# A change to a kernel

A Trainium2 kernel in Tile. Each change is traced through the code before it is run; then its result is given, and at the end why.

## The inputs

From the reference program:

~~~python
D_MODEL = 1024
BATCH = 1
SEQ = 1024
DEPTH = 1
DEC_BATCH = 1
DEC_SEQ = 32
PAST_LEN = 1024
CHUNK = 64
Q_BLOCK = 128
N_HEADS_A = D_MODEL // 256
HEAD_DIM_A = 64
V_DIM_A = 2 * HEAD_DIM_A
QK_WIDTH = N_HEADS_A * 2 * HEAD_DIM_A
WIDTH_A = N_HEADS_A * V_DIM_A
WIDTH_B = D_MODEL - WIDTH_A
A_COLS = 2 * QK_WIDTH + WIDTH_A
IN_COLS = A_COLS + 2 * WIDTH_B
CONV_WIDTH = 31
CONV_PAD = CONV_WIDTH - 1
D_FF = 4 * D_MODEL
N_BUCKETS = 32
MAX_DISTANCE = 128
EPS = 1e-6
NEG_INF = -1e30
kernel_name = 'hymba_diffattn_conformer_stream_step'
_drawn_inputs = setup_inputs
def setup_inputs(seed: int = 0) -> dict:
    key = jax.random.key(seed)
    ks = jax.random.split(key, 24)
    n = jax.random.normal
    f = jnp.float32
    H = N_HEADS_A
    return {
        'x_prompt': n(ks[0], (BATCH, SEQ, D_MODEL), f),
        'x_sample': n(ks[1], (DEC_BATCH, DEC_SEQ, D_MODEL), f),
        'cache_k': n(ks[2], (DEPTH, DEC_BATCH, PAST_LEN, H, 2 * HEAD_DIM_A), f),
        'cache_v': n(ks[3], (DEPTH, DEC_BATCH, PAST_LEN, H, V_DIM_A), f),
        'state_conv': 0.5 * n(ks[4], (DEPTH, DEC_BATCH, CONV_PAD, WIDTH_B), f),
        'rel_bias': 0.5 * n(ks[5], (N_BUCKETS, H), f),
        'ln1_g': 1.0 + 0.05 * n(ks[6], (DEPTH, D_MODEL), f),
        'w_in': n(ks[7], (DEPTH, D_MODEL, IN_COLS), f) * D_MODEL ** -0.5,
        'lambda_q1': 0.1 * n(ks[8], (DEPTH, HEAD_DIM_A), f),
        'lambda_k1': 0.1 * n(ks[9], (DEPTH, HEAD_DIM_A), f),
        'lambda_q2': 0.1 * n(ks[10], (DEPTH, HEAD_DIM_A), f),
        'lambda_k2': 0.1 * n(ks[11], (DEPTH, HEAD_DIM_A), f),
        'subln_g': 1.0 + 0.05 * n(ks[12], (DEPTH, V_DIM_A), f),
        'w_dw': n(ks[13], (DEPTH, CONV_WIDTH, WIDTH_B), f) * CONV_WIDTH ** -0.5,
        'b_dw': 0.02 * n(ks[14], (DEPTH, WIDTH_B), f),
        'conv_ln_g': 1.0 + 0.05 * n(ks[15], (DEPTH, WIDTH_B), f),
        'conv_ln_b': 0.02 * n(ks[16], (DEPTH, WIDTH_B), f),
        'w_out': n(ks[17], (DEPTH, WIDTH_A + WIDTH_B, D_MODEL), f) * (WIDTH_A + WIDTH_B) ** -0.5,
        'ln2_g': 1.0 + 0.05 * n(ks[18], (DEPTH, D_MODEL), f),
        'w_up': n(ks[19], (DEPTH, D_MODEL, D_FF), f) * D_MODEL ** -0.5,
        'w_down': n(ks[20], (DEPTH, D_FF, D_MODEL), f) * D_FF ** -0.5,
        'ln_f_g': 1.0 + 0.05 * n(ks[21], (D_MODEL,), f),
    }
def setup_inputs(seed=0):
    import zlib
    import numpy as np
    out = dict(_drawn_inputs(seed))
    spreads = {}
    factors = {'lambda_k1': 8.0, 'lambda_q2': 8.0, 'b_dw': 4.026, 'conv_ln_b': 7.218}
    for name, (base, spread) in spreads.items():
        noise = np.random.default_rng([zlib.crc32(name.encode()), seed]).standard_normal(out[name].shape)
        drawn = base * np.exp(spread * noise) if base else spread * noise
        out[name] = __import__('jax').numpy.asarray(drawn.astype(out[name].dtype))
    for name, factor in factors.items():
        out[name] = (out[name] * factor).astype(out[name].dtype)
    return out
~~~

## The kernel

This version passes the check below. Parts that the changes do not touch are left out, as marked.

~~~python
from collections import deque
from contextlib import ExitStack
import concourse.bass as bass
import concourse.tile as tile
from concourse import mybir
from concourse._compat import with_exitstack
F32 = mybir.dt.float32
F32R = mybir.dt.float32r
AF = mybir.ActivationFunctionType
ALU = mybir.AluOpType
AX = mybir.AxisListType
P = 128
D = 1024
KC = D // P
NT = 1024
NS = 32
TOK = NT + NS
H = 4
HD = 64
VD = 128
WB = 512
DFF = 4096
CW = 31
PAD = CW - 1
EPS = 1e-6
BIG = 1e30
LAM_INIT = 0.2
GRP = ((0, 384), (384, 384), (768, 288))
TT = [(P * j, P, j // 3, P * (j % 3)) for j in range(8)] + [(NT, NS, 2, 256)]
ORDER, ATT_RATE, CONV_OFF, TAIL_RATE = "a0bc1d23", 4, 3000, 4
OUT_OFF, LN_RATE, LN_AT, TL = 1000, 6, 17, True
C_ID, C_SC, C_M, C_CUT, C_J, C_OH, C_SS, C_END = 0, 128, 192, 194, 0, 128, 512, 640
@with_exitstack
def hybrid_step(ctx: ExitStack, tc: tile.TileContext, t):
    nc = tc.nc
    PS = bass.MemoryType.PSUM
    cp = ctx.enter_context(tc.tile_pool(name="cp", bufs=1))
    act = ctx.enter_context(tc.tile_pool(name="act", bufs=1))
    bigp = ctx.enter_context(tc.tile_pool(name="bigp", bufs=8))
    psS = ctx.enter_context(tc.tile_pool(name="psS", bufs=2, space=PS))
    psM = ctx.enter_context(tc.tile_pool(name="psM", bufs=2, space=PS))
    psT = ctx.enter_context(tc.tile_pool(name="psT", bufs=2, space=PS))
    dram = ctx.enter_context(tc.tile_pool(name="dram", bufs=1, space=bass.MemoryType.DRAM))
    dma = nc.sync.dma_start
    x_p, x_s = t["x_prompt"][0], t["x_sample"][0]
    w_in, w_out = t["w_in"][0], t["w_out"][0]
    w_up, w_down = t["w_up"][0], t["w_down"][0]
    def split(pool, raw, kc, n, eng=None):
        hi = pool.tile([P, kc, n], F32R, tag="whi", name="whi")
        nc.scalar.activation(hi[:], raw, AF.Copy)
        lo = pool.tile([P, kc, n], F32R, tag="wlo", name="wlo")
        (eng or nc.vector).tensor_tensor(lo[:], raw, hi[:].bitcast(F32), ALU.subtract)
        return hi, lo
    def load_block(w, c0, ks=range(KC), eng=None, early=False):
        r = {}
        rp, rt = (tTp, "tT") if early else (rawp, "raw")
        for q in range(0, len(ks), 4):
            kk = ks[q : q + 4]
            n = len(kk)
            raw = rp.tile([P, 4, P], F32, tag=rt, name="raw")
            assert list(kk) == list(range(kk[0], kk[0] + n))
            dma(raw[:, :n], w[P * kk[0] : P * kk[0] + P * n, c0 : c0 + P].rearrange("(c p) n -> p c n", p=P))
            hi, lo = split(wp, raw[:, :n], n, P, eng)
            for c, k in enumerate(kk):
                r[k] = (hi[:, c, :], lo[:, c, :])
        return r
    def load_piece(src):
        kc, n = src.shape[1], src.shape[2]
        raw = wp2.tile([P, kc, n], F32, tag="raw", name="raw", bufs=3)
        dma(raw[:], src)
        return split(wp2, raw[:], kc, n)
    def load_cols(w, c0, n=256, order=(0, 1)):
        r = {}
        for q in order:
            hi, lo = load_piece(w[512 * q : 512 * q + 512, c0 : c0 + n].rearrange("(c p) n -> p c n", p=P))
            for c in range(4):
                r[4 * q + c] = (hi[:, c, :], lo[:, c, :])
        return r
    def products(out, w, ks, cols, xh, xl, k_outer=False):
        seq = [(a, b, k) for a, b in ((0, xh), (0, xl), (1, xh)) for k in ks]
        if k_outer:
            seq.sort(key=lambda e: ks.index(e[2]))
        for i, (a, b, k) in enumerate(seq):
            nc.tensor.matmul(out, w[k][a][:, cols], b[k], start=i == 0, stop=i == len(seq) - 1)
    def out_psum():
        a = psS.tile([P, 2, 512], F32, tag="S", name="pa")
        b = psM.tile([P, 512], F32, tag="mm", name="pb")
        views = [a[:, 0, 0:384], a[:, 1, 0:384], b[:, 0:288]]
        return a[:, :, 0:384], b[:, 0:288], views
    bg = deque()
    def later(fn, off):
        p = tc.cur_priority
        tc.cur_priority = p + off
        fn()
        tc.cur_priority = p
    def tick(n):
        for _ in range(n):
            if bg:
                bg.popleft()()
    cst = cp.tile([P, C_CUT], F32, tag="cst", name="cst")
    mhalf = cp.tile([P, 4], F32, tag="mhalf", name="mhalf")
    ones = cp.tile([P, 1], F32, tag="ones", name="ones")
    nc.gpsimd.memset(mhalf[:], -0.5)
    nc.gpsimd.memset(ones[:], 1.0)
    ident = cst[:, C_ID : C_ID + P]
    def act_tiles(nm):
        hi = [act.tile([P, KC, w], F32R, tag=f"ah{g}", name=f"{nm}h{g}") for g, (_, w) in enumerate(GRP)]
        lo = [act.tile([P, KC, w], F32R, tag=f"al{g}", name=f"{nm}l{g}") for g, (_, w) in enumerate(GRP)]
        return hi, lo
    x2 = [None] * KC
    ph1 = ExitStack()
    wp = ph1.enter_context(tc.tile_pool(name="wp", bufs=4))
    rawp = ph1.enter_context(tc.tile_pool(name="rawp", bufs=2))
    tTp = ph1.enter_context(tc.tile_pool(name="tTp", bufs=2))
    accp = ph1.enter_context(tc.tile_pool(name="accp", bufs=4))
    w4 = ph1.enter_context(tc.tile_pool(name="w4", bufs=5))
    w2 = ph1.enter_context(tc.tile_pool(name="w2", bufs=4))
    d0p = ph1.enter_context(tc.tile_pool(name="d0p", bufs=1))
    stp = ph1.enter_context(tc.tile_pool(name="stp", bufs=2))
    ldp = ph1.enter_context(tc.tile_pool(name="ldp", bufs=2))
    up_ = ph1.enter_context(tc.tile_pool(name="up", bufs=2))
    vp = ph1.enter_context(tc.tile_pool(name="vp", bufs=2))
    sm = ph1.enter_context(tc.tile_pool(name="sm", bufs=4))
    def small_params():
        cs2 = tTp.tile([P, C_END], F32, tag="tT", name="cs2")
        dma(cs2[:], t["cst2"])
        rows = tTp.tile([P, 640], F32, tag="tT", name="rows")
# ... lines 128 to 133 left out
        st = ldp.tile([P, WB], F32, tag="ld", name="st")
        dma(st[0:PAD, :], t["state_conv"][0, 0])
        ps = psT.tile([P, 512], F32, tag="tp", name="pprm")
# ... lines 137 to 140 left out
        pcol = cp.tile([P, 21], F32, tag="pcol", name="pcol")
# ... lines 142 to 144 left out
        wdw = cp.tile([P, 4, 48], F32, tag="wdw", name="wdw")
# ... lines 146 to 150 left out
        st2 = cp.tile([P, 4, 32], F32, tag="st2", name="st2")
# ... lines 152 to 154 left out
        lq = w2.tile([P, 4, HD], F32, tag="w2", name="lq")
        for i, nm in enumerate(("lambda_q1", "lambda_k1", "lambda_q2", "lambda_k2")):
            dma(lq[:, i, :], t[nm].broadcast_to([P, HD]))
        ld = sm.tile([P, 4], F32, tag="ld", name="ld", bufs=1)
# ... lines 159 to 163 left out
        neglam = cp.tile([P, 2], F32, tag="neglam", name="neglam")
# ... lines 165 to 169 left out
        rb = sm.tile([32, H], F32, tag="rb", name="rb", bufs=1)
        dma(rb[:], t["rel_bias"])
        pb = psT.tile([P, 512], F32, tag="tp", name="pbv")
        nc.tensor.matmul(pb[0:H, 0:384], rb[:], cs2[0:32, C_OH : C_OH + 384], start=True, stop=True)
        bv = w2.tile([H, 384], F32, tag="w2", name="bv")
        nc.vector.tensor_copy(bv[:], pb[0:H, 0:384])
        bvd = dram.tile([H, 384], F32, tag="bvd", name="bvd")
        dma(bvd[:], bv[:])
        hk = w4.tile([P, H, 256], F32, tag="w4", name="hk")
        hs = w2.tile([64, 2, 160], F32, tag="w2", name="hs")
# ... lines 180 to 185 left out
        nbd = dram.tile([H, P, 256], F32, tag="nbd", name="nbd")
        for h2 in range(2):
            pn = psT.tile([P, 512], F32, tag="tp", name="pn")
# ... lines 189 to 192 left out
            nb = w2.tile([P, 2, 256], F32, tag="w2", name="nb")
# ... lines 194 to 196 left out
        pn = psT.tile([P, 512], F32, tag="tp", name="pn2")
# ... lines 198 to 200 left out
        sb = w2.tile([P, 2, 160], F32, tag="w2", name="sb")
        nc.vector.tensor_copy(sb[:].rearrange("p h k -> p (h k)"), pn[:, 0:320])
        sbd = dram.tile([P, 2, 160], F32, tag="sbd", name="sbd")
# ... lines 204 to 208 left out
    def x_load(j):
        c0, n, g, gc = TT[j]
        xts[j] = w4.tile([P, D], F32, tag="w4", name="xt")
        dma(xts[j][:n], x_p[c0 : c0 + n] if n == P else x_s)
    def x_tile(j):
        c0, n, g, gc = TT[j]
        xt = xts[j]
        xn = accp.tile([P, D], F32, tag="acc", name="xn")
        ss = sm.tile([P, 1], F32, tag="ss", name="ss")
        nc.scalar.activation(xn[:n], xt[:n], AF.Square, accum_out=ss[:n])
        rs = sm.tile([P, 1], F32, tag="rs", name="rs")
# ... lines 220 to 222 left out
        ps = psS.tile([P, 8, P], F32, tag="S", name="pst")
# ... lines 224 to 236 left out
    def dense(w, kind, ix, g):
        c0, n = GRP[g]
        pt = psM.tile([P, 512], F32, tag="mm", name="pm")
        ps = pt[:, 0:n]
        products(ps, w, range(KC), slice(0, P), *hx[g])
        if kind == "b":
            if g == 0:
                u2s[ix] = up_.tile([P, 1116], F32, tag="u2", name="u2")
# ... lines 245 to 257 left out
        elif kind == "q":
            if g == 0:
                kq["q", ix] = kq_tiles()
                qbs[ix] = vp.tile([P, 2, NS], F32, tag="qb", name="qb", bufs=3)
# ... lines 262 to 272 left out
        else:
            if g == 0:
                tT[kind, ix] = tTp.tile([P, TOK], F32, tag="tT", name="tT")
            nc.scalar.activation(tT[kind, ix][:, c0 : c0 + n], ps, AF.Copy)
    def natural(src, ps, half):
        for s in range(4):
            c0 = 512 * half + P * s
            nc.tensor.transpose(ps[:, P * s : P * s + P], src[:, c0 : c0 + P], ident)
    def kq_tiles():
        return [bigp.tile([P, TOK], F32R, tag="big", name=nm) for nm in ("kqh", "kql")]
    def kq_split(src):
        hi, lo = kq_tiles()
        nc.scalar.activation(hi[:, 0:NT], src[:, 0:NT], AF.Copy)
        nc.vector.tensor_tensor(lo[:, 0:NT], src[:, 0:NT], hi[:, 0:NT].bitcast(F32), ALU.subtract)
        return hi, lo
    def dense_end(kind, ix):
        if kind == "a":
            u2 = u2s[ix]
            nc.gpsimd.memset(u2[:, 0:PAD], 0.0)
            nc.vector.tensor_copy(u2[:, 1054:1084], st2[:, ix, 0:PAD])
            ps = psM.tile([P, 512], F32, tag="mm", name="pco")
            nc.tensor.transpose(ps[0:PAD, 0:P], u2[:, 1024:1054], ident)
            nc.tensor.transpose(ps[0:PAD, P : 2 * P], u2[:, 1086:1116], ident)
            co = stp.tile([32, 256], F32, tag="st", name="co")
            nc.scalar.activation(co[0:PAD, :], ps[0:PAD, 0 : 2 * P], AF.Copy, scale=0.5)
            dma(t["o_conv_prompt"][0, 0, :, P * ix : P * ix + P], co[0:PAD, 0:P])
            dma(t["o_conv_sample"][0, 0, :, P * ix : P * ix + P], co[0:PAD, P : 2 * P])
            for j in range(49):
                later(lambda: conv_step(ix, j), CONV_OFF)
            if ix == 3:
                for g in range(3):
                    for j in range(3 * g, 3 * g + 3):
                        bg.append(lambda j=j: ln_tile(j))
                    for cb in range(4):
                        bg.append(lambda g=g, cb=cb: ln_back(g, cb))
        elif kind == "k":
            kT = tT.pop(("k", ix))
            kq["k", ix] = kq_split(kT)
            kns[ix] = vp.tile([P, NS], F32, tag="kns", name="kns", bufs=3)
            nc.vector.tensor_copy(kns[ix][:], kT[:, NT:TOK])
            for half in range(2):
                ps = psM.tile([P, 512], F32, tag="mm", name="pk")
                natural(kT, ps, half)
                st = stp.tile([P, 4, P], F32, tag="st", name="stk")
                nc.scalar.activation(st[:].rearrange("p j d -> p (j d)"), ps[:], AF.Copy)
                dma(
                    t["o_k_prompt"][0, 0, 512 * half : 512 * half + 512, ix, :].rearrange("(j p) d -> p j d", p=P),
                    st[:],
                )
            ps = psM.tile([P, 512], F32, tag="mm", name="pk2")
            nc.tensor.transpose(ps[0:NS, 0:P], kT[:, NT:TOK], ident)
            st = stp.tile([P, P], F32, tag="st", name="stk2")
            nc.scalar.activation(st[0:NS, 0:P], ps[0:NS, 0:P], AF.Copy)
            dma(t["o_k_sample"][0, 0, :, ix, :], st[0:NS, 0:P])
        elif kind == "v":
            vT = tT.pop(("v", ix))
            nbs[ix] = vp.tile([P, 256], F32, tag="nb", name="nb")
            dma(nbs[ix][:], nbd[ix])
            Vh[ix] = vp.tile([P, 8, P], F32, tag="V", name="V")
            for half in range(2):
                ps = psM.tile([P, 512], F32, tag="mm", name="pv")
                natural(vT, ps, half)
                nc.scalar.activation(Vh[ix][:, 4 * half : 4 * half + 4, :], ps[:].rearrange("p (j d) -> p j d", j=4), AF.Copy)
            ps = psM.tile([P, 512], F32, tag="mm", name="pv2")
            nc.tensor.transpose(ps[0:NS, 0:P], vT[:, NT:TOK], ident)
            vn[ix] = vp.tile([NS, P], F32, tag="vn", name="vn")
            nc.scalar.activation(vn[ix][:], ps[0:NS, 0:P], AF.Copy)
            dma(t["o_v_prompt"][0, 0, :, ix, :].rearrange("(j p) d -> p j d", p=P), Vh[ix][:])
            dma(t["o_v_sample"][0, 0, :, ix, :], vn[ix][:])
    NY, NE = 543, 558
    d0s = {}
    def conv_step(cb, j):
        u0, u1 = u2s[cb][:, 0:1116:2], u2s[cb][:, 1:1116:2]
        if j == 0:
            acc[cb] = accp.tile([P, 1088], F32, tag="acc", name="acc")
# ... lines 348 to 353 left out
        elif j == 16:
            d0s[cb] = d0p.tile([P, NE], F32, tag="d0", name="d0")
            nc.vector.tensor_tensor(d0s[cb][:], u0, u1, ALU.subtract)
        elif j < 33:
            i = j - 17
            nc.vector.scalar_tensor_tensor(
                y0, d0s[cb][:, i : i + NY], wt[:, 16 + i : 17 + i], y1 if i == 0 else y0, ALU.mult, ALU.add
            )
        elif j == 33:
            nc.vector.tensor_tensor(u1[:, 0 : NE - 1], u0[:, 1:NE], u1[:, 0 : NE - 1], ALU.subtract)
        else:
            i = j - 34
            nc.vector.scalar_tensor_tensor(
# ... lines 367 to 369 left out
    def ln_tile(j):
        c0, n, g, gc = TT[j]
        a0 = c0 if n == P else 1054
        ps = psM.tile([P, 512], F32, tag="mm", name="pln")
        for cb in (3, 2, 1, 0):
            nc.tensor.transpose(ps[:n, P * cb : P * cb + P], acc[cb][:, a0 : a0 + n], ident)
        if j % 2 == 0:
            yn[j // 2] = up_.tile([P, 2, WB], F32, tag="u2", name="yn")
        y = yn[j // 2][:, j % 2, :]
        nc.scalar.activation(y[:n], ps[:n], AF.Copy)
        st = sm.tile([P, 6], F32, tag="st6", name="st6")
        nc.vector.bn_stats(st[:n], y[:n])
        mv = sm.tile([P, 2], F32, tag="mv", name="mv")
        nc.vector.bn_aggr(mv[:n], st[:n])
        rs = sm.tile([P, 2], F32, tag="rsl", name="rsl")
        nc.vector.tensor_scalar(rs[:n, 0:1], mv[:n, 1:2], EPS, None, ALU.add)
        nc.gpsimd.tensor_tensor(rs[:n, 0:1], rs[:n, 0:1], mhalf[:n, 0:1], ALU.pow)
        nc.vector.scalar_tensor_tensor(rs[:n, 1:2], mv[:n, 0:1], -1.0, rs[:n, 0:1], ALU.mult, ALU.mult)
        nc.scalar.activation(y[:n], y[:n], AF.Identity, scale=rs[:n, 0:1], bias=rs[:n, 1:2])
    def ln_back(g, cb):
        c0, w = GRP[g]
        ps = psM.tile([P, 512], F32, tag="mm", name="plb")
        for j in range(3 * g, 3 * g + 3):
            _, n, _, gc = TT[j]
            nc.tensor.transpose(ps[:, gc : gc + n], yn[j // 2][:n, j % 2, P * cb : P * cb + P], ident[:n, :n])
        th = stp.tile([P, 384], F32, tag="st", name="thc")
        gs, bs = pcol[:, 4 + cb : 5 + cb], pcol[:, 8 + cb : 9 + cb]
        nc.scalar.activation(th[:, :w], ps[:, :w], AF.Tanh, scale=gs, bias=bs)
        z2 = acc[cb][:, c0 : c0 + w]
        nc.scalar.activation(z2, ps[:, :w], AF.Identity, scale=gs, bias=bs)
        nc.vector.scalar_tensor_tensor(z2, th[:, :w], 1.0, z2, ALU.add, ALU.mult)
    def to_cat(kc, g, src, c, n):
        hi, lo = cath[g][:, kc, c : c + n], catl[g][:, kc, c : c + n]
        nc.scalar.activation(hi, src, AF.Copy)
        nc.vector.tensor_tensor(lo, src, hi.bitcast(F32), ALU.subtract)
    spilled = {}
    ascr = dram.tile([P, 2, 3, TOK], F32, tag="ascr", name="ascr")
    def att_scores(h, i, s0):
        nk = P * (i + 1)
        near = min(nk, 256)
        far = nk - near
        nbv = nbs[h][:, 256 - near : 256]
        mn = sm.tile([P, 4], F32, tag="mn", name="mn")
        s1 = sm.tile([P, 2], F32, tag="s1", name="s1")
        if i < 4:
            st = psS.tile([P, 2, 512], F32, tag="S", name="ps")
            sc = [st[:, m, 0:nk] for m in range(2)]
        else:
            sc = [psS.tile([P, 1024], F32, tag="S", name="ps")[:, 0:nk] for m in range(2)]
        (kh, kl), (qh, ql) = kq["k", h], kq["q", h]
        for c0 in range(0, nk, 512):
            c1 = min(nk, c0 + 512)
            for n, (a, b) in enumerate(((qh, kh), (qh, kl), (ql, kh))):
                for m in range(2):
                    r = slice(HD * m, HD * m + HD)
                    nc.tensor.matmul(
                        sc[m][:, c0:c1], a[r, P * i : P * i + P], b[r, c0:c1], start=n == 0, stop=n == 2
                    )
        if far and i < 4:
            nc.vector.tensor_reduce(mn[:, 0:2], st[:, :, 0:far], AX.X, ALU.min)
        pm = []
        for m in range(2):
            if far and i >= 4:
                nc.vector.tensor_reduce(mn[:, m : m + 1], sc[m][:, 0:far], AX.X, ALU.min)
            nc.vector.tensor_tensor_reduce(
                sc[m][:, far:nk], sc[m][:, far:nk], nbv, 1.0, mn[:, m : m + 1] if far else 3e38, ALU.add, ALU.min,
                mn[:, 2 + m : 3 + m],
            )
            if i >= 4 or m == 0:
                pt = w4.tile([P, 1024], F32, tag="w4", name="p")
            p = pt if i >= 4 else pt[:, 512 * m : 512 * m + 512]
            nc.scalar.activation(
                p[:, 0:nk], sc[m], AF.Exp, bias=mn[:, 2 + m : 3 + m], scale=-1.0,
                accum_out=s0 if m == 0 else s1[:, 0:1],
            )
            pm.append(p)
        nc.vector.reciprocal(s1[:, 1:2], s1[:, 0:1])
        nc.vector.scalar_tensor_tensor(s1[:, 1:2], s1[:, 1:2], neglam[:, 0:1], s0, ALU.mult, ALU.mult)
        nc.vector.scalar_tensor_tensor(pm[0][:, 0:nk], pm[1][:, 0:nk], s1[:, 1:2], pm[0][:, 0:nk], ALU.mult, ALU.add)
        return pm[0]
    def att_values(h, i, a, o, ss):
        nb_ = i + 1
        aT = w4.tile([P, 1024], F32, tag="w4", name="aT") if i >= 4 else w2.tile([P, 512], F32, tag="w2", name="aT")
        for j0 in range(0, nb_, 4):
            j1 = min(nb_, j0 + 4)
            ps = psT.tile([P, 512], F32, tag="tp", name="pat")
            for j in range(j0, j1):
                nc.tensor.transpose(ps[:, P * (j - j0) : P * (j - j0) + P], a[:, P * j : P * j + P], ident)
            nc.scalar.activation(aT[:, P * j0 : P * j1], ps[:, 0 : P * (j1 - j0)], AF.Copy)
        po = psT.tile([P, P], F32, tag="tp", name="po")
        for j in range(nb_):
            nc.tensor.matmul(po[:], aT[:, P * j : P * j + P], Vh[h][:, j, :], start=j == 0, stop=j == nb_ - 1)
        nc.scalar.activation(o, po[:], AF.Square, accum_out=ss)
        nc.scalar.activation(o, po[:], AF.Copy)
    def sub_norm(h, g, o, ss, n, nb_, s0, gc):
        rs = sm.tile([P, 3], F32, tag="rsq" if s0 is not None else "rss", name="rsq", bufs=2)
        if s0 is None:
            nc.vector.tensor_scalar(rs[:n, :nb_], ss[:n, :nb_], 1.0 / VD, EPS, ALU.mult, ALU.add)
        else:
            nc.vector.scalar_tensor_tensor(rs[:, :nb_], s0[:, :nb_], EPS, s0[:, :nb_], ALU.mult, ALU.mult)
            nc.vector.scalar_tensor_tensor(rs[:, :nb_], ss[:, :nb_], 1.0 / VD, rs[:, :nb_], ALU.mult, ALU.add)
        nc.gpsimd.tensor_tensor(rs[:n, :nb_], rs[:n, :nb_], mhalf[:n, :nb_], ALU.pow)
        nc.vector.tensor_tensor(
            o[:n, :nb_, :], o[:n, :nb_, :], rs[:n, :nb_].unsqueeze(2).to_broadcast([n, nb_, P]), ALU.mult
        )
        ps = psT.tile([P, 512], F32, tag="tp", name="pot")
        for b in range(nb_):
            nc.tensor.transpose(ps[:, n * b : n * b + n], o[:n, b, :], ident[:n, :n])
        if s0 is None:
            parts = [(h + b, slice(n * b, n * b + n), gc, n) for b in range(nb_)]
        else:
            parts = [(h, slice(0, n * nb_), gc, n * nb_)]
        for hc, sl, c, m in parts:
            if cath[0] is None:
                hi = w2.tile([P, 384], F32R, tag="w2", name="ahi")[:, 0:m]
                lo = w2.tile([P, 384], F32R, tag="w2", name="alo")[:, 0:m]
            else:
                hi, lo = cath[g][:, hc, c : c + m], catl[g][:, hc, c : c + m]
            nc.scalar.activation(hi, ps[:, sl], AF.Copy, scale=pcol[:, 20:21])
            nc.vector.scalar_tensor_tensor(
                lo, ps[:, sl], pcol[:, 20:21], hi.bitcast(F32), ALU.mult, ALU.subtract
            )
            if cath[0] is None:
                c0 = GRP[g][0] + c
                for n_, a in enumerate((hi, lo)):
                    dma(ascr[:, n_, hc, c0 : c0 + m], a.bitcast(F32))
                spilled[hc, g] = spilled.get((hc, g), 0) + m
    def from_scratch():
        for g, (c0, n) in enumerate(GRP):
            hs_ = [[h for h in range(3) if (h, g) in spilled and spilled[h, g] == m] for m in (n, 256)]
            for m, hh in zip((n, 256), hs_):
                if hh:
                    for n_, a in enumerate((cath, catl)):
                        nc.gpsimd.dma_start(
                            a[g][:, hh[0] : hh[-1] + 1, 0:m], ascr[:, n_, hh[0] : hh[-1] + 1, c0 : c0 + m]
                        )
    ssc = {}
    def sample_scores(pr, half):
        ck = t["cache_k"][0, 0]
        if half == 0:
            ssc[pr] = w4.tile([P, TOK], F32, tag="w4", name="psm")
        for hh in range(2):
            h = 2 * pr + hh
            kn = ldp.tile([P, 4, P], F32, tag="ld", name="kn")
            dma(kn[:], ck[512 * half : 512 * half + 512, h, :].rearrange("(j p) d -> p j d", p=P))
            pk = psT.tile([P, 512], F32, tag="tp", name="pkc")
            for s in range(4):
                nc.tensor.transpose(pk[:, P * s : P * s + P], kn[:, s, :], ident)
            kc = w2.tile([P, 512], F32, tag="w2", name="kc")
            nc.scalar.activation(kc[:], pk[:], AF.Copy)
            r = slice(64 * hh, 64 * hh + 64)
            ps = psT.tile([P, 512], F32, tag="tp", name="pss")
            nc.tensor.matmul(ps[r, :], qbs[h][:].rearrange("p m q -> p (m q)"), kc[:], start=True, stop=True)
            nc.scalar.activation(ssc[pr][r, 512 * half : 512 * half + 512], ps[r, :], AF.Copy)
    def sample_att(pr):
        cv = t["cache_v"][0, 0]
        p = ssc.pop(pr)
        pn = psT.tile([P, 512], F32, tag="tp", name="psn")
        for hh in range(2):
            h = 2 * pr + hh
            r = slice(64 * hh, 64 * hh + 64)
            nc.tensor.matmul(pn[r, 0:NS], qbs[h][:].rearrange("p m q -> p (m q)"), kns[h][:], start=True, stop=True)
        sb = ldp.tile([P, 160], F32, tag="ld", name="sb")
        dma(sb[:], sbd[:, pr, :])
        mn = sm.tile([P, 1], F32, tag="mns", name="mns", bufs=1)
        nc.vector.tensor_tensor(p[:, 896:1024], p[:, 896:1024], sb[:, 0:128], ALU.add)
        nc.vector.tensor_tensor(p[:, 1024:TOK], pn[:, 0:NS], sb[:, 128:160], ALU.add)
        nc.vector.tensor_reduce(mn[:, 0:1], p[:], AX.X, ALU.min)
        s = sm.tile([P, 4], F32, tag="ssm", name="ssm", bufs=1)
        nc.scalar.activation(p[:], p[:], AF.Exp, bias=mn[:, 0:1], scale=-1.0, accum_out=s[:, 0:1])
        nc.vector.reciprocal(s[:, 3:4], s[:, 0:1])
        misc = w2.tile([P, 384], F32, tag="w2", name="misc")
        cf = misc[:, 0:64]
        nc.vector.tensor_scalar(cf, cst[:, C_SC : C_SC + 64], s[:, 3:4], neglam[:, 1:2], ALU.mult, ALU.mult)
        pt = psT.tile([P, 512], F32, tag="tp", name="pst2")
        for j in range(8):
            nc.tensor.matmul(pt[:, 64 * j : 64 * j + 64], p[:, P * j : P * j + P], cf, start=True, stop=True)
        aT = w2.tile([P, 512], F32, tag="w2", name="aTs")
        nc.scalar.activation(aT[:], pt[:], AF.Copy)
        pt2 = psT.tile([P, 512], F32, tag="tp", name="pst3")
        nc.tensor.matmul(pt2[0:NS, 0:64], p[:, 1024:TOK], cf, start=True, stop=True)
        aTn = misc[0:NS, 64:128]
        nc.scalar.activation(aTn, pt2[0:NS, 0:64], AF.Copy)
        o = misc[:, 128:384].rearrange("p (b d) -> p b d", b=2)
        ss = sm.tile([P, 3], F32, tag="sss", name="sss", bufs=1)
        for hh in range(2):
            h = 2 * pr + hh
            po = psT.tile([P, P], F32, tag="tp", name="pso")
            for half in range(2):
                vc = ldp.tile([P, 4, P], F32, tag="ld", name="vc")
                dma(vc[:], cv[512 * half : 512 * half + 512, h, :].rearrange("(j p) d -> p j d", p=P))
                for s_ in range(4):
                    j = 4 * half + s_
                    nc.tensor.matmul(
                        po[0:NS, :], aT[:, 64 * j + 32 * hh : 64 * j + 32 * hh + 32], vc[:, s_, :],
                        start=j == 0, stop=False,
                    )
            nc.tensor.matmul(
                po[0:NS, :], aTn[:, 32 * hh : 32 * hh + 32], vn[h][:], start=False, stop=True
            )
            nc.scalar.activation(o[0:NS, hh, :], po[0:NS, :], AF.Square, accum_out=ss[0:NS, hh : hh + 1])
            nc.scalar.activation(o[0:NS, hh, :], po[0:NS, :], AF.Copy)
        sub_norm(2 * pr, 2, o, ss, NS, 2, None, 256)
    def resid(ob):
        x2[ob] = bigp.tile([P, TOK], F32, tag="big", name="x2")
        xt = tTp.tile([P, 8, P], F32, tag="tT", name="xr")
        cs = slice(P * ob, P * ob + P)
        dma(xt[:], x_p[:, cs].rearrange("(j p) d -> p j d", p=P))
        xt2 = ldp.tile([NS, P], F32, tag="ld", name="xr2")
        dma(xt2[:], x_s[:, cs])
        for g, (c0, w) in enumerate(GRP):
            ps = psM.tile([P, 512], F32, tag="mm", name="pxr")
            for j in range(3 * g, 3 * g + 3):
                _, n, _, gc = TT[j]
                nc.tensor.transpose(ps[:, gc : gc + n], xt[:, j, :] if n == P else xt2[:], ident[:n, :n])
            nc.scalar.activation(x2[ob][:, c0 : c0 + w], ps[:, :w], AF.Copy)
    att = deque()
    s0s, os_ = {}, {}
    cur = {}
    def scores(h, i):
        g = i // 3
        if i % 3 == 0:
            s0s[h, g] = sm.tile([P, 3], F32, tag="s0", name="s0")
        cur[h, i] = att_scores(h, i, s0s[h, g][:, i % 3 : i % 3 + 1])
    def unit(h, i):
        if i == 0:
            scores(h, 0)
        if i < 7:
            scores(h, i + 1)
        g = i // 3
        if i % 3 == 0:
            os_[h, g] = (
                w2.tile([P, 3, P], F32, tag="w2", name="o"), sm.tile([P, 3], F32, tag="ssq", name="ssq")
            )
        o, ss = os_[h, g]
        att_values(h, i, cur.pop((h, i)), o[:, i % 3, :], ss[:, i % 3 : i % 3 + 1])
        if i in (2, 5, 7):
            sub_norm(h, g, o, ss, P, i % 3 + 1, s0s[h, g], 0)
    def att_tick(n):
        for _ in range(n):
            if att:
                att.popleft()()
    A0, B0 = 1536, 2048
    kvq = lambda h: [(512 + P * h, "k", h), (P * h, "q", h), (1024 + P * h, "v", h)]
    glu = lambda c: [(B0 + P * c, "b", c), (A0 + P * c, "a", c)]
    blocks = []
    for c in ORDER:
        blocks += kvq(int(c)) if c.isdigit() else glu("abcd".index(c))
    cath, catl = [None] * 3, [None] * 3
    x_load(0)
    dma(cst[:], t["cst"])
    g1b = accp.tile([P, D], F32, tag="acc", name="g1b")
    dma(g1b[:], t["ln1_g"].broadcast_to([P, D]))
    x_load(1)
    x_load(2)
    ws = [load_block(w_in, blocks[0][0], eng=nc.gpsimd)]
    x_tile(0)
    x_tile(1)
    x_tile(2)
    ws.append(load_block(w_in, blocks[1][0], eng=nc.gpsimd, early=True))
    for g in range(3):
        if g < 2:
# ... lines 632 to 638 left out
    for n in range(2):
        dense_end(blocks[n][1], blocks[n][2])
    nw = load_block(w_in, blocks[2][0], eng=nc.gpsimd)
    quota = 0.0
    for n in range(2, len(blocks)):
        _, kind, ix = blocks[n]
        w = nw
        if n + 1 < len(blocks):
            nw = load_block(w_in, blocks[n + 1][0], eng=nc.gpsimd)
        quota = min(quota + ATT_RATE, len(att) + 0.99)
        att_tick(int(quota))
        quota -= int(quota)
        for g in range(3):
            dense(w, kind, ix, g)
        dense_end(kind, ix)
        if kind == "v":
            us = [lambda h=ix, i=i: unit(h, i) for i in range(8)]
            if ix % 2:
                us.insert(0, lambda pr=ix // 2: sample_att(pr))
            att.extend(us)
        if kind == "q" and ix % 2:
            for half in (1, 0):
                att.appendleft(lambda pr=ix // 2, half=half: sample_scores(pr, half))
        if n >= LN_AT:
            tick(LN_RATE)
    cath, catl = act_tiles("cat")
    cx = [([cath[g][:, k, :] for k in range(KC)], [catl[g][:, k, :] for k in range(KC)]) for g in range(3)]
    for g, (c0, w) in enumerate(GRP):
        for cb in range(4):
            bg.append(lambda cb=cb, g=g, c0=c0, w=w: to_cat(4 + cb, g, acc[cb][:, c0 : c0 + w], 0, w))
    def out_part(ob, w, ks):
        for g, (c0, n) in enumerate(GRP):
            pt = psM.tile([P, 512], F32, tag="mm", name="pm")
            products(pt[:, 0:n], w, ks, slice(0, P), *cx[g], k_outer=True)
            xs = x2[ob][:, c0 : c0 + n]
            nc.vector.tensor_tensor(xs, pt[:, 0:n], xs, ALU.add)
    while len(att) > 7:
        att_tick(1)
        tick(TAIL_RATE)
    from_scratch()
    KA, KB = [0, 1, 2], [4, 5, 6, 7, 3]
    def first_part(ob):
        resid(ob)
        out_part(ob, load_block(w_out, P * ob, KA), KA)
    for ob in range(4):
        later(lambda: first_part(ob), OUT_OFF)
    nw = load_block(w_out, 0, KB)
    todo = deque(range(4))
    while att or todo:
        att_tick(1)
        tick(TAIL_RATE)
        if not att:
            while bg:
                tick(1)
            ob = todo.popleft()
            w = nw
            if todo:
                nw = load_block(w_out, P * (ob + 1), KB)
            out_part(ob, w, KB)
    for ob in range(4, KC):
        resid(ob)
    ph1.close()
    ph2 = ExitStack()
    wp2 = ph2.enter_context(tc.tile_pool(name="wp2", bufs=4, reuse_waits="tile"))
    fp = ph2.enter_context(tc.tile_pool(name="fp", bufs=4, reuse_waits="tile"))
    tp2 = ph2.enter_context(tc.tile_pool(name="tp2", bufs=2, reuse_waits="tile"))
    ssacc = tp2.tile([P, TOK], F32, tag="r", name="ssacc")
    lnfb = tp2.tile([P, D], F32, tag="lnfb", name="lnfb", bufs=1)
    dma(lnfb[:], t["ln_f_g"].unsqueeze(0).broadcast_to([P, D]))
    korder = [4, 5, 6, 7, 0, 1, 2, 3]
    def square_sum(ob, g):
        c0, w = GRP[g]
        xs = x2[ob][:, c0 : c0 + w]
        if ob == 0:
            nc.scalar.activation(ssacc[:, c0 : c0 + w], xs, AF.Square)
        else:
            sq = tp2.tile([P, 384], F32, tag="hf", name="sq2")
            nc.scalar.activation(sq[:, :w], xs, AF.Square)
            nc.vector.tensor_tensor(ssacc[:, c0 : c0 + w], ssacc[:, c0 : c0 + w], sq[:, :w], ALU.add)
    def wout_evict(ob, g, ps):
        c0, w = GRP[g]
        xs = x2[ob][:, c0 : c0 + w]
        nc.vector.tensor_tensor(xs, ps, xs, ALU.add)
        square_sum(ob, g)
    h2h, h2l = [None] * 3, [None] * 3
    def norm2(g):
        c0, w = GRP[g]
        ps = psT.tile([P, 512], F32, tag="tp", name="pn2")
        for b in range(3):
            n = min(P, w - P * b)
            nc.tensor.matmul(ps[:n, b : b + 1], ssacc[:, c0 + P * b : c0 + P * b + n], ones[:], start=True, stop=True)
        rs = tp2.tile([P, 4], F32, tag="rs2", name="rs2")
        for sl, n in ((slice(0, 3), P),) if w == 384 else ((slice(0, 2), P), (slice(2, 3), NS)):
            nc.vector.tensor_scalar(rs[:n, sl], ps[:n, sl], 1.0 / D, EPS, ALU.mult, ALU.add)
            nc.gpsimd.tensor_tensor(rs[:n, sl], rs[:n, sl], mhalf[:n, sl], ALU.pow)
        pr = psT.tile([P, 512], F32, tag="tp", name="prs")
        for b in range(3):
            n = min(P, w - P * b)
            nc.tensor.matmul(
                pr[:, P * b : P * b + n], rs[:n, b : b + 1].to_broadcast([n, P]), ident[:n, :n], start=True, stop=True
            )
        h2h[g] = act.tile([P, KC, w], F32R, tag=f"ah{g}", name=f"h2h{g}")
        h2l[g] = act.tile([P, KC, w], F32R, tag=f"al{g}", name=f"h2l{g}")
        for k in range(KC):
            hf = tp2.tile([P, 384], F32, tag="hf", name="hf")
            nc.vector.scalar_tensor_tensor(
                hf[:, :w], x2[k][:, c0 : c0 + w], pcol[:, 12 + k : 13 + k], pr[:, :w], ALU.mult, ALU.mult
            )
            nc.scalar.activation(h2h[g][:, k, :], hf[:, :w], AF.Copy)
            nc.vector.tensor_tensor(h2l[g][:, k, :], hf[:, :w], h2h[g][:, k, :].bitcast(F32), ALU.subtract)
    for g in range(3):
        for ob in range(4):
            square_sum(ob, g)
    wl = [load_cols(w_out, 512, order=(1, 0)), load_cols(w_out, 768, order=(1, 0))]
    wu = None
    for g in range(3):
        for ob in range(4, 8):
            ps = psM.tile([P, 512], F32, tag="mm", name="pw")
            v = ps[:, 0 : GRP[g][1]]
            products(v, wl[(ob - 4) // 2], korder, slice(P * (ob % 2), P * (ob % 2) + P), *cx[g])
            wout_evict(ob, g, v)
        norm2(g)
    hx2 = [([h2h[g][:, k, :] for k in range(KC)], [h2l[g][:, k, :] for k in range(KC)]) for g in range(3)]
    NFG = DFF // 256
    def load_down(fg):
        r = {}
        for half in range(2):
            hi, lo = load_piece(
                w_down[256 * fg : 256 * fg + 256, 512 * half : 512 * half + 512].rearrange("(c p) n -> p c n", p=P)
            )
            for db in range(4):
                r[4 * half + db] = {
                    c: (hi[:, c, P * db : P * db + P], lo[:, c, P * db : P * db + P]) for c in range(2)
                }
        return r
    def up(fg, w):
        fh, fl = [], []
        for cc in range(2):
# ... lines 777 to 779 left out
            r = tp2.tile([P, TOK], F32, tag="r", name="r")
# ... lines 781 to 783 left out
            hi = fp.tile([P, TOK], F32R, tag="fh", name="fh")
            lo = fp.tile([P, TOK], F32R, tag="fl", name="fl")
# ... lines 786 to 791 left out
    def down(fg, w, fx):
        for db in range(8):
            a, b, v = out_psum()
            for g in range(3):
                products(v[g], w[db], range(2), full, *fx[g])
            xs = x2[db][:, 0:768].rearrange("p (b n) -> p b n", b=2)
            nc.vector.tensor_tensor(xs, a, xs, ALU.add)
            nc.vector.tensor_tensor(x2[db][:, 768:TOK], b, x2[db][:, 768:TOK], ALU.add)
# ... lines 800 to 808 left out
    def final(j):
        c0, n, g, gc = TT[j]
        ps = psS.tile([P, 8, P], F32, tag="S", name="pf")
# ... lines 812 to 814 left out
        y = tp2.tile([P, TOK], F32, tag="r", name="y")
        ss = tp2.tile([P, 1], F32, tag="ssf", name="ssf")
# ... lines 817 to 821 left out
    for g in range(3):
        c0, wd_ = GRP[g]
        for db in range(8):
            ps = psM.tile([P, 512], F32, tag="mm", name="pd")
# ... lines 826 to 831 left out
_INS = ["x_prompt", "x_sample", "cache_k", "cache_v", "state_conv", "rel_bias", "ln1_g", "w_in",
        "lambda_q1", "lambda_k1", "lambda_q2", "lambda_k2", "subln_g", "w_dw", "b_dw", "conv_ln_g",
        "conv_ln_b", "w_out", "ln2_g", "w_up", "w_down", "ln_f_g"]
_OUTS = [
# ... lines 836 to 839 left out
def _bucket(rel):
    n = abs(rel)
    if n < 8:
        b = n
    else:
        b = 8 + sum(n >= s for s in (12, 16, 23, 32, 46, 64, 91))
    return b + (16 if rel > 0 else 0)
# ... lines 847 to 855 left out
    for hh in range(2):
# ... lines 857 to 863 left out
def kernel(**inputs):
# ... lines 865 to 871 left out
    for name in _INS:
        a = _np.ascontiguousarray(inputs[name])
        arrays[f"in_{name}"] = a
        t[name] = nc.dram_tensor(f"in_{name}", a.shape, _mybir.dt.from_np(a.dtype), kind="ExternalInput").ap()
    for name, a in _constants().items():
        arrays[f"in_{name}"] = a
        t[name] = nc.dram_tensor(f"in_{name}", a.shape, F32, kind="ExternalInput").ap()
    for name, shape in _OUTS:
        t[name] = nc.dram_tensor(name, shape, F32, kind="ExternalOutput").ap()
# ... lines 881 to 885 left out
~~~

## The check

Each version is built for the chip and then run in the instruction-level simulator with its race detector on. The run must end, and the outputs must be finite and agree with the reference within bounds. A version can fail by a data race, a semaphore race, a deadlock, NaN or inf, wrong values, a read of memory that it has not written, or a refusal by the build. The simulator fills memory that was never written with NaN and refuses most reads of bytes that still belong to an earlier tile. Tile gives a tile its slot at its first write; tiles of one tag take their slots in the order in which the code first writes them, while other ready work may be reordered; a deadlock over slots is found when the kernel is built.

## Change 1, to the kernel above

~~~diff
--- before.py
+++ after.py
@@ -403,7 +403,8 @@
         nc.scalar.activation(hi, src, AF.Copy)
         nc.vector.tensor_tensor(lo, src, hi.bitcast(F32), ALU.subtract)
     spilled = {}
-    ascr = dram.tile([P, 2, 3, TOK], F32, tag="ascr", name="ascr")
+    pend = []
+    ascr = dram.tile([P, 2, H, TOK], F32, tag="ascr", name="ascr")
     def att_scores(h, i, s0):
         nk = P * (i + 1)
         near = min(nk, 256)
@@ -472,6 +473,8 @@
         nc.vector.tensor_tensor(
             o[:n, :nb_, :], o[:n, :nb_, :], rs[:n, :nb_].unsqueeze(2).to_broadcast([n, nb_, P]), ALU.mult
         )
+        return lambda: sub_norm_out(h, g, o, n, nb_, s0, gc)
+    def sub_norm_out(h, g, o, n, nb_, s0, gc):
         ps = psT.tile([P, 512], F32, tag="tp", name="pot")
         for b in range(nb_):
             nc.tensor.transpose(ps[:, n * b : n * b + n], o[:n, b, :], ident[:n, :n])
@@ -493,22 +496,32 @@
                 c0 = GRP[g][0] + c
                 for n_, a in enumerate((hi, lo)):
                     dma(ascr[:, n_, hc, c0 : c0 + m], a.bitcast(F32))
-                spilled[hc, g] = spilled.get((hc, g), 0) + m
+                spilled.setdefault(g, {}).setdefault(hc, []).append((c, m))
     def from_scratch():
-        for g, (c0, n) in enumerate(GRP):
-            hs_ = [[h for h in range(3) if (h, g) in spilled and spilled[h, g] == m] for m in (n, 256)]
-            for m, hh in zip((n, 256), hs_):
-                if hh:
+        for g, per in spilled.items():
+            c0 = GRP[g][0]
+            runs = []
+            for hc in sorted(per):
+                spans = []
+                for c, m in sorted(per[hc]):
+                    if spans and sum(spans[-1]) == c:
+                        spans[-1] = (spans[-1][0], spans[-1][1] + m)
+                    else:
+                        spans.append((c, m))
+                if runs and runs[-1][1] == hc and runs[-1][2] == spans:
+                    runs[-1][1] = hc + 1
+                else:
+                    runs.append([hc, hc + 1, spans])
+            for h0, h1, spans in runs:
+                for c, m in spans:
                     for n_, a in enumerate((cath, catl)):
-                        nc.gpsimd.dma_start(
-                            a[g][:, hh[0] : hh[-1] + 1, 0:m], ascr[:, n_, hh[0] : hh[-1] + 1, c0 : c0 + m]
-                        )
+                        nc.gpsimd.dma_start(a[g][:, h0:h1, c : c + m], ascr[:, n_, h0:h1, c0 + c : c0 + c + m])
     ssc = {}
-    def sample_scores(pr, half):
+    def sample_scores(pr, half, hh):
         ck = t["cache_k"][0, 0]
-        if half == 0:
+        if half == 0 and hh == 0:
             ssc[pr] = w4.tile([P, TOK], F32, tag="w4", name="psm")
-        for hh in range(2):
+        if True:
             h = 2 * pr + hh
             kn = ldp.tile([P, 4, P], F32, tag="ld", name="kn")
             dma(kn[:], ck[512 * half : 512 * half + 512, h, :].rearrange("(j p) d -> p j d", p=P))
@@ -521,8 +534,8 @@
             ps = psT.tile([P, 512], F32, tag="tp", name="pss")
             nc.tensor.matmul(ps[r, :], qbs[h][:].rearrange("p m q -> p (m q)"), kc[:], start=True, stop=True)
             nc.scalar.activation(ssc[pr][r, 512 * half : 512 * half + 512], ps[r, :], AF.Copy)
-    def sample_att(pr):
-        cv = t["cache_v"][0, 0]
+    sat = {}
+    def sample_softmax(pr):
         p = ssc.pop(pr)
         pn = psT.tile([P, 512], F32, tag="tp", name="psn")
         for hh in range(2):
@@ -541,18 +554,28 @@
         misc = w2.tile([P, 384], F32, tag="w2", name="misc")
         cf = misc[:, 0:64]
         nc.vector.tensor_scalar(cf, cst[:, C_SC : C_SC + 64], s[:, 3:4], neglam[:, 1:2], ALU.mult, ALU.mult)
+        sat[pr] = p, misc, cf
+    def sample_combine(pr):
+        p, misc, cf = sat[pr]
         pt = psT.tile([P, 512], F32, tag="tp", name="pst2")
         for j in range(8):
             nc.tensor.matmul(pt[:, 64 * j : 64 * j + 64], p[:, P * j : P * j + P], cf, start=True, stop=True)
         aT = w2.tile([P, 512], F32, tag="w2", name="aTs")
         nc.scalar.activation(aT[:], pt[:], AF.Copy)
+        sat[pr] = aT, misc
         pt2 = psT.tile([P, 512], F32, tag="tp", name="pst3")
         nc.tensor.matmul(pt2[0:NS, 0:64], p[:, 1024:TOK], cf, start=True, stop=True)
+        nc.scalar.activation(misc[0:NS, 64:128], pt2[0:NS, 0:64], AF.Copy)
+    sss = {}
+    def sample_values(pr, hh):
+        cv = t["cache_v"][0, 0]
+        aT, misc = sat[pr]
         aTn = misc[0:NS, 64:128]
-        nc.scalar.activation(aTn, pt2[0:NS, 0:64], AF.Copy)
         o = misc[:, 128:384].rearrange("p (b d) -> p b d", b=2)
-        ss = sm.tile([P, 3], F32, tag="sss", name="sss", bufs=1)
-        for hh in range(2):
+        if hh == 0:
+            sss[pr] = sm.tile([P, 3], F32, tag="sss", name="sss", bufs=1)
+        ss = sss[pr]
+        if True:
             h = 2 * pr + hh
             po = psT.tile([P, P], F32, tag="tp", name="pso")
             for half in range(2):
@@ -569,7 +592,8 @@
             )
             nc.scalar.activation(o[0:NS, hh, :], po[0:NS, :], AF.Square, accum_out=ss[0:NS, hh : hh + 1])
             nc.scalar.activation(o[0:NS, hh, :], po[0:NS, :], AF.Copy)
-        sub_norm(2 * pr, 2, o, ss, NS, 2, None, 256)
+        if hh == 1:
+            pend.append(sub_norm(2 * pr, 2, o, ss, NS, 2, None, 256))
     def resid(ob):
         x2[ob] = bigp.tile([P, TOK], F32, tag="big", name="x2")
         xt = tTp.tile([P, 8, P], F32, tag="tT", name="xr")
@@ -583,7 +607,7 @@
                 _, n, _, gc = TT[j]
                 nc.tensor.transpose(ps[:, gc : gc + n], xt[:, j, :] if n == P else xt2[:], ident[:n, :n])
             nc.scalar.activation(x2[ob][:, c0 : c0 + w], ps[:, :w], AF.Copy)
-    att = deque()
+    att, smp = deque(), deque()
     s0s, os_ = {}, {}
     cur = {}
     def scores(h, i):
@@ -603,12 +627,18 @@
             )
         o, ss = os_[h, g]
         att_values(h, i, cur.pop((h, i)), o[:, i % 3, :], ss[:, i % 3 : i % 3 + 1])
+        flush()
         if i in (2, 5, 7):
-            sub_norm(h, g, o, ss, P, i % 3 + 1, s0s[h, g], 0)
+            pend.append(sub_norm(h, g, o, ss, P, i % 3 + 1, s0s[h, g], 0))
+    def flush():
+        while pend:
+            pend.pop(0)()
     def att_tick(n):
         for _ in range(n):
             if att:
                 att.popleft()()
+            if smp:
+                smp.popleft()()
     A0, B0 = 1536, 2048
     kvq = lambda h: [(512 + P * h, "k", h), (P * h, "q", h), (1024 + P * h, "v", h)]
     glu = lambda c: [(B0 + P * c, "b", c), (A0 + P * c, "a", c)]
@@ -653,12 +683,17 @@
         dense_end(kind, ix)
         if kind == "v":
             us = [lambda h=ix, i=i: unit(h, i) for i in range(8)]
+            att.extend(us)
             if ix % 2:
-                us.insert(0, lambda pr=ix // 2: sample_att(pr))
-            att.extend(us)
+                pr = ix // 2
+                smp.append(lambda pr=pr: sample_softmax(pr))
+                smp.append(lambda pr=pr: sample_combine(pr))
+                for hh in range(2):
+                    smp.append(lambda pr=pr, hh=hh: sample_values(pr, hh))
         if kind == "q" and ix % 2:
-            for half in (1, 0):
-                att.appendleft(lambda pr=ix // 2, half=half: sample_scores(pr, half))
+            for half in range(2):
+                for hh in range(2):
+                    smp.append(lambda pr=ix // 2, half=half, hh=hh: sample_scores(pr, half, hh))
         if n >= LN_AT:
             tick(LN_RATE)
     cath, catl = act_tiles("cat")
@@ -688,6 +723,9 @@
         att_tick(1)
         tick(TAIL_RATE)
         if not att:
+            while smp:
+                att_tick(1)
+            flush()
             while bg:
                 tick(1)
             ob = todo.popleft()
~~~

### Trace

1. Hunks in order.
- `pend = []`; DRAM `ascr` grows from 3 to `H` = 4 heads.
- `sub_norm` is cut after the scaling of `o`; transposes (`psT` "tp"), `ahi`/`alo` ("w2") and the spill move to the deferred `sub_norm_out`.
- `spilled` becomes spans per group and head; `from_scratch` merges them into gpsimd DMAs to `cath`/`catl`.
- `sample_scores` handles one `hh` per call ("w4", "ld", "tp", "w2").
- `sample_att` splits into `sample_softmax`, `sample_combine`, `sample_values` (`misc`, `aTs` in "w2", `psm` in "w4", "sss").
- New deque `smp`; `unit` calls `flush()`; `att_tick` pops one `smp` entry after each `att` entry.
- The block loop queues sample work on `smp`; the tail drains `smp` and flushes.

2. Schedule. ORDER gives blocks 0 b0, 1 a0, 2 k0, 3 q0, 4 v0, 5 b1, 6 a1, 7 b2, 8 a2, 9 k1, 10 q1, 11 v1, 12 b3, 13 a3, 14 k2, 15 q2, 16 v2, 17 k3, 18 q3, 19 v3. The tick count is `int(min(quota + 4, len(att) + 0.99))`; `len(smp)` does not enter it.
- n=5, 6: units (0,0..3), (0,4..7), `smp` empty.
- n=7..11: `att` empty, 0 ticks. After n=10 `smp` holds four scores entries, after n=11 eight entries.
- n=12: units (1,0..3), each followed by `sample_scores(0,...)`.
- n=13: (1,4) softmax, (1,5) combine, (1,6) values 0, (1,7) values 1.
- n=17, 18: head 2. n=19: `att` empty, 0 ticks.
- After the loop `att` has 8 units and `smp` 8 entries; `while len(att) > 7` runs (3,0) and scores(1,0,0). The tail repeats the n=12, 13 pairing for head 3 and pair 1.

3. Do the three-buffer and two-buffer `vp` tags survive the later sample work? Pair 0 reads `qbs[0..1]`, `kns[0..1]`, `vn[0..1]` at n=12, 13, before q2, k2, v2 (n=14..16) allocate again. Pair 1 reads heads 2 and 3, the newest tiles of each tag. These tags raise no conflict.

4. Spill bookkeeping. Before `act_tiles("cat")`, flushes occur up to unit (2,7). `sub_norm_out` for (2, g=2) is appended after that flush, so it runs in unit (3,0), when `cath[0]` is set, and writes `cath[2][:, 2, 0:256]` directly. Spilled: g=0, 1 heads 0..2 span (0,384); g=2 heads 0, 1 spans (0,256) and (256,32), merged because `sum((0,256)) == 256` into (0,288). Reads of `ascr` cover only written columns, and head 3 is never spilled. Pair 1's 32 columns are written by the tail `flush()` before `out_part(ob, w, KB)`.

5. `first_part` runs `out_part(..., KA)` with `KA = [0, 1, 2]` over `cx[2]`, columns 0:288, right after `from_scratch`. Who writes `cath[2][:, 2, 256:288]` by then? That is `sub_norm_out` of pair 1, parts `(h + b, ..., gc=256, 32)` with h=2. In the passing version `sample_att(1)` was inserted at the front of `att` and ran in `while len(att) > 7`, before `first_part`. Now `sample_values(1,1)` runs with unit (3,7) and its output at the tail `flush()`, after `first_part` in code order. The matmuls read unwritten bytes of tag "ah2"/"al2", which earlier held the first activation tiles (`hx`, allocation left out). In a run this read is refused. A run needs a build, so slot cycles come next.

6. Tag "w2", `bufs=4`, first writes in code order through n=12, 13. `o` is allocated before `att_values` but first written after `aT`.
- Entering n=12, o(0,2) is live until the flush in (1,0).
- (1,0): aT, o(1,0), ahi, alo, kc. At alo: o(1,0), ahi, alo plus o(0,2), whose transposes precede. `aT` is released by the PV matmuls. It fits.
- (1,3): aT, o(1,1), then the flush: o(1,0) is read by the transposes, ahi, alo. It fits.
- (1,4): `aT` is "w4"; softmax writes `misc`. Live: o(1,1), misc.
- (1,5): combine writes `aTs`. Live: o(1,1), misc, aTs.
- (1,6): `att_values` writes o(1,2): four live. Then `flush()` runs `sub_norm_out(1,1)`: transposes read o(1,1) into `pot` and release it. `ahi` takes that slot: misc, aTs, o(1,2), ahi.

7. `alo` now needs a fifth slot. Who can release one?
- `ahi`: its readers include `scalar_tensor_tensor(lo, ps[:, sl], pcol[:, 20:21], hi.bitcast(F32), ...)`, the instruction that first writes `alo`. It cannot be released before that.
- o(1,2): written again in (1,7) and read by `sub_norm_out(1,2)` in unit (2,0). Those transposes write a later "tp" tile.
- `aTs`: last read in `sample_values(0,1)`; `misc`: last read in the deferred sample `sub_norm_out`, by transposes into a later `pot`.

8. Can later work run ahead and free `aTs`? "tp" has two slots; `pot` of (1,1) holds one until the `alo` instruction reads it. The other slot serves the later "tp" tiles in order: pso(0,0), then unit (1,7): pat, pat, po, then pso(0,1).
- pso(0,0): needs `vc` ("ld") and `aTs`, evicts into `misc`; it can complete.
- pat of (1,7): needs `cur[1,7]`, computed in unit (1,6), and `aT` in "w4" (5 slots). Live there: the two `p` tiles of (1,7), one released after the combine; `psm` was released in combine. `aT` gets a slot.
- po(1,7) evicts into o(1,2), already held. The flush in (1,7) finds `pend` empty.
- pso(0,1): needs two more `vc`; `sb` is long released. It reads `aTs` last and releases it.
None of these needs a new "w2" tile. The check states that ready work may be reordered, so `aTs` frees a slot and `alo` is written. Step 7 shows a stall, not a cycle. `sub_norm` at (1,7) writes "rsq" (two buffers), whose earlier tiles were consumed by their own multiply.

9. The next flush, in (2,0): aT(2,0) and o(2,0) come first with o(1,2) and `misc` live. aT is released by its matmul; `pend.pop()` takes the sample part first, so its ahi and alo fit beside o(1,2) and o(2,0) once `misc` is released; o(1,2) is released by its transposes after that. The sample part releases `misc` by its transposes, and each ahi/alo pair leaves through its DMAs. For head 3 `hi`/`lo` are `cath`/`catl`, so "w2" holds at most o(3,1), misc, aTs, o(3,2): four.

10. "w4" with `psm` held for longer: it lives from (1,0) to (1,5). In (1,4): psm, `cur[1,4]`, two `p` of (1,5), `aT`: five slots of five. In (1,5): psm, `cur[1,5]`, two `p`, `aT`: five again, with `aT(1,4)` released. It fits exactly. In head 3 the same counts hold.

11. Priority of `first_part`: `later(..., OUT_OFF)` shifts scheduling only. Dependencies follow the traced access history, so no edge runs from the later write of `cath[2][:, 2, 256:288]` to the earlier read; the write is ordered behind the read. The read therefore always comes first, for all four `ob`. The lines left out of `dense` do not bear on this.

12. Weighing. The read of step 5 happens on every schedule: `products` takes `cath[2][:, 2, :]` and `catl[2][:, 2, :]` whole, and columns 256:288 still belong to the earlier tile of the tag. The "w2" pressure of steps 6 to 8 is resolved if the scheduler runs `sample_values(0,1)` ahead; if it commits in-order queues too early, a build deadlock would be met first, which is possible but not shown. The forecast is the refused read.

Verdict before the run: it reads memory that it has not written, or goes out of bounds (chance of passing: 3 in 100).

### Result

The version read memory that it had not written, or went out of bounds.

~~~text
RuntimeError: Attempt to read data for sbuf tensor cath2_4087 (id: 487) accessed memory that's potentially conflicting with
  - hTh2_118 (line 107, id: 11)
~~~

## Trying a fix

Step 5 found it. `cath2_4087` is `cath[2]`; `hTh2_118`, first written as the activations, is the tag's earlier owner. The message omits the columns. A repair must move head 2's product past the tail `flush()`: moving it to `KB` keeps the new `smp` order.

~~~diff
--- before.py
+++ after.py
@@ -712,5 +712,5 @@
         tick(TAIL_RATE)
     from_scratch()
-    KA, KB = [0, 1, 2], [4, 5, 6, 7, 3]
+    KA, KB = [0, 1], [4, 5, 6, 7, 2, 3]
     def first_part(ob):
         resid(ob)
~~~

`first_part` then reads only heads 0 and 1, which `from_scratch` fills whole. `KB` runs after both flushes, so heads 2 and 3 are complete. `load_block` cuts `KB` into [4, 5, 6, 7] and [2, 3]: its assertion holds, and it still takes two `whi`/`wlo` pairs per call. The new summation order changes only rounding. The build got through the slot pressure before; a hidden fault in the later sample work is the remaining risk. Chance of passing: 86 in 100.

The patched version passed the check.

The run confirms that the four early projections no longer read head 2's late columns; the patched version was not run on a chip. The patch cures the fault. It gives up the early product of head 2 in all three groups, although only 32 columns of the last group came late. That `hTh2_118` was "first written as the activations" rests on left-out lines, so it is only likely. So the try said too much with "must": head 2's product could have stayed early. Draining `smp` and then calling `flush()` before `first_part` was another place to mend, untested; the drain alone would leave the late write in `pend`.

## Why change 1 failed

The simulator's rule decides: most reads of bytes that still belong to an earlier tile are refused, and these matmuls' reads are among them. Before the change, `us.insert(0, ...)` put `sample_att(1)` first of nine entries in `att`, so `while len(att) > 7` ran it before `first_part`.

The code settles that a chip would be harmed too: the matmuls would take stale bytes in place of head 2's values for the 32 sample tokens in `x2[0..3]` (not run).

The trace in hindsight. Steps 5 and 11 decided it and hold: the late columns are read first, and no dependency reorders this. Step 8 argued that "w2" stalls without a cycle, because `sample_values(0,1)` can run ahead; step 12 still left a deadlock over its slots open. The build gave a program that ran, so that doubt is closed; the patched version keeps the same "w2" and "w4" code and sizes, and it passed.

To carry over. When work is moved to a later queue or deferred behind a flush, list each column range it writes and check that the write still stands, in code order, before every early reader of that range, such as a partial output projection over some heads.
